# A change to a kernel

A Trainium2 kernel in raw Bass. Each change is traced through the code before it is run; then its result is given, and at the end why.

## The inputs

From the reference program:

~~~python
D_MODEL = 1024
BATCH = 1
SEQ = 256
DEPTH = 4
HEAD_DIM = 128
N_HEADS = D_MODEL // HEAD_DIM
N_DIFF_HEADS = D_MODEL // (2 * HEAD_DIM)
D_FF = 2816
ROPE_THETA = 500000.0
ROT_DIM = HEAD_DIM // 4
Q_BLOCK = 128
N_MIXERS = 3
EPS = 1e-6
NEG = -1e30
SB_NEG = -1e4
N_SB = (DEPTH + 2) // 3
N_DIFF = (DEPTH + 1) // 3
N_FOX = DEPTH // 3
kernel_name = "hybrid_sb_diff_fox_macaron"
F32 = jnp.float32
_drawn_inputs = setup_inputs
def setup_inputs(seed: int = 0) -> dict:
    key = jax.random.key(seed)
    ks = jax.random.split(key, 13)
    D, F = D_MODEL, D_FF
    x = jax.random.normal(ks[0], (BATCH, SEQ, D), F32)
    norm_g = 1.0 + 0.02 * jax.random.normal(ks[1], (DEPTH, 3, D), F32)
    final_g = 1.0 + 0.02 * jax.random.normal(ks[2], (D,), F32)
    ffn_w_gate = jax.random.normal(ks[3], (DEPTH, 2, D, F), F32) * D ** -0.5
    ffn_w_up = jax.random.normal(ks[4], (DEPTH, 2, D, F), F32) * D ** -0.5
    ffn_w_down = jax.random.normal(ks[5], (DEPTH, 2, F, D), F32) * F ** -0.5
    w_qkv = jax.random.normal(ks[6], (DEPTH, D, 3 * D), F32) * D ** -0.5
    w_o = jax.random.normal(ks[7], (DEPTH, D, D), F32) * D ** -0.5
    diff_lambda = 0.1 * jax.random.normal(ks[8], (N_DIFF, 4, HEAD_DIM), F32)
    diff_subln_g = 1.0 + 0.02 * jax.random.normal(ks[9], (N_DIFF, 2 * HEAD_DIM), F32)
    fox_w_f = jax.random.normal(ks[10], (N_FOX, D, N_HEADS), F32) * 0.5 * D ** -0.5
    fox_b_f = 2.0 + 0.1 * jax.random.normal(ks[11], (N_FOX, N_HEADS), F32)
    return {"x": x, "norm_g": norm_g, "final_g": final_g,
            "ffn_w_gate": ffn_w_gate, "ffn_w_up": ffn_w_up, "ffn_w_down": ffn_w_down,
            "w_qkv": w_qkv, "w_o": w_o,
            "diff_lambda": diff_lambda, "diff_subln_g": diff_subln_g,
            "fox_w_f": fox_w_f, "fox_b_f": fox_b_f}
def setup_inputs(seed=0):
    import zlib
    import numpy as np
    out = dict(_drawn_inputs(seed))
    spreads = {}
    factors = {'final_g': 7.805, 'diff_subln_g': 14.876, 'fox_b_f': 31.064, 'fox_w_f': 8.0}
    for name, (base, spread) in spreads.items():
        noise = np.random.default_rng([zlib.crc32(name.encode()), seed]).standard_normal(out[name].shape)
        drawn = base * np.exp(spread * noise) if base else spread * noise
        out[name] = __import__('jax').numpy.asarray(drawn.astype(out[name].dtype))
    for name, factor in factors.items():
        out[name] = (out[name] * factor).astype(out[name].dtype)
    return out
~~~

## The kernel

This version passes the check below. Parts that the changes do not touch are left out, as marked.

~~~python
import math
from contextlib import ExitStack
import numpy as np
import concourse.bass as bass
from concourse import mybir
F32 = mybir.dt.float32
F32R = mybir.dt.float32r
ALU = mybir.AluOpType
ACT = mybir.ActivationFunctionType
AX_X = mybir.AxisListType.X
P = 128
D, T, FF, DEPTH = 1024, 256, 2816, 4
HD = 128
DT = D // P
TB = T // P
COLS = 256
CHUNK = DT * COLS
HALF = CHUNK // 2
UNITS = FF // COLS
SEVEN = 2, 4, 7, 9
PLAIN = [s for s in range(UNITS) if s not in SEVEN and s - 1 not in SEVEN]
PAIRS = D // COLS
FFN_CHUNKS = 3 * UNITS + 3 * len(SEVEN)
ATT_CHUNKS = 4 * PAIRS
CHUNKS = DEPTH * (2 * FFN_CHUNKS + ATT_CHUNKS)
NORMS = 3 * DEPTH + 1
V_BANK = 2, 3, 2, 0
APART = 1, 2, 0, 3
BANKS = 4
HALF_D = D // 2
FIRST_KS = DT // 2
EARLY_LOADS = 20
CONSTS = 5
IDLE_TURNS = 20
IDLE_BETWEEN = 8
RAW = 5
DMA_SCRATCH = 4096
RING = 6
SCALE = HD ** -0.5
EPS = 1e-6
NEG = -1e30
TRI = T + P
ROWS = slice(0, P), slice(P, TRI)
STICK, DIFF, FOX = range(3)
KINDS = [i % 3 for i in range(DEPTH)]
LAM_INIT = 0.8 - 0.6 * math.exp(-0.3 * KINDS.index(DIFF))
ROT = 32
C_ONES, C_IDENT, C_LATER, C_CUM = 0, 128, 256, 384
C_STRICT_T, C_CAUSAL, C_COS, C_SIN = 640, 1024, 1408, 1664
C_END = 1920
HALVES_SWAPPED = [(i + ROT // 2) % ROT for i in range(ROT)]
ATT_ORDER = ([("v", 0), ("v", 1), ("q", 0), ("k", 0), ("v", 2), ("v", 3), ("q", 1), ("k", 1)]
             + [x for j in range(2, PAIRS) for x in (("q", j), ("k", j), ("o", j - 2))]
             + [("o", PAIRS - 2), ("o", PAIRS - 1)])
FORMS = "t3", "t2", "t4"
PARTS = "b11", "t1", "t2", "b21", "t3", "t4", "b22"
def chained(s):
    return s in SEVEN and s - 2 in SEVEN
def pair_order(s):
    if chained(s):
        return [("b11", s), ("t1", s), ("b21", s), ("down", s - 2), ("t2", s), ("b22", s), ("t3", s),
                ("down", s - 1), ("t4", s)]
    return [("b11", s), ("t1", s), ("t2", s), ("b21", s), ("t3", s), ("down", s - 1), ("t4", s), ("b22", s)]
def following(s):
    return SEVEN[SEVEN.index(s) + 1]
def part_count(s, what):
    return [part for part, unit in pair_order(s) if unit == s].index(what) + 1
def block_count(s, which):
    return (("c11", "c22", "c12", "c21") if chained(s) else ("c11", "c22", "c21", "c12")).index(which) + 1
def sum_count(which):
    return ("c22", "c12").index(which) + 1
# ... lines 72 to 83 left out
FFN_ORDER = ffn_order()
# ... lines 85 to 113 left out
SUMS, EXTRA = RAW, RAW + 1
# ... lines 115 to 151 left out
USES, LOADS = plan()
ADD_FROM = [i for i, load in enumerate(LOADS) if load[0] == "b12"]
LAST_SUM = [c for c, use in enumerate(USES) if use[0] == "t1"][-1]
def trunk(nc, stream, x_in, gains, consts, lam_in, subln_in, wf_in, bf_in, final_in, out):
    with ExitStack() as ctx:
        def sb(name, shape, dt=F32):
            return ctx.enter_context(nc.sbuf_tensor(name, shape, dt))
        def sem(name):
            return ctx.enter_context(nc.semaphore(name))
        with ExitStack() as attention_ctx:
            v = attention_ctx.enter_context(nc.sbuf_tensor("v", [P, TB, D], F32))
            q_t = attention_ctx.enter_context(nc.sbuf_tensor("q_t", [P, 2, T], F32))
            k_t = attention_ctx.enter_context(nc.sbuf_tensor("k_t", [P, 2, T], F32))
            w_t = attention_ctx.enter_context(nc.sbuf_tensor("w_t", [P, 2, TRI], F32))
            r_diag = attention_ctx.enter_context(nc.sbuf_tensor("r_diag", [P, T], F32))
# ... lines 167 to 175 left out
        with ExitStack() as form_ctx:
            scratch_r = form_ctx.enter_context(nc.sbuf_tensor("scratch_r", [P, 4, 2 * TRI], F32R))
            wide_r = form_ctx.enter_context(nc.sbuf_tensor("wide_r", [P, DT * TRI], F32R))
# ... lines 179 to 183 left out
        with ExitStack() as cst_ctx:
            cst_r = cst_ctx.enter_context(nc.sbuf_tensor("cst_r", [P, C_END], F32R))
# ... lines 186 to 212 left out
        acc = ctx.enter_context(nc.psum_tensor("acc", [P, 4, 512], F32))
        work = ctx.enter_context(nc.psum_tensor("work", [P, 4, 512], F32))
# ... lines 215 to 290 left out
        cum_dram = nc.dram_tensor("cum_rows", (8, T), F32, kind="Internal").ap()
# ... lines 292 to 294 left out
        def raw_at(place):
            return raw[:, place, :] if place < RAW else extra[:, place - RAW, :]
        def token_sum(i):
            return wide_flat[:, i * HALF_D:(i + 1) * HALF_D]
        S1, S2, S3, S4 = 1, 0, 4, 2
        def token_hi(i):
            if i in (S1, S2):
                at = 0 if i == S1 else 2
                return scratch_r[:, at:at + 2, 2 * T:2 * TRI]
            at = 5 if i == S3 else 3
            return wide_r[:, at * HALF_D:(at + 1) * HALF_D]
        def token_part(i, k):
            at = 0 if i == S1 else 2 if i == S2 else 5 if i == S3 else 3
            if i in (S1, S2):
                hi = scratch_r[:, at + k // 2, 2 * T + k % 2 * P:2 * T + (k % 2 + 1) * P]
            else:
                hi = wide_r[:, at * HALF_D + k * P:at * HALF_D + (k + 1) * P]
            return hi, wide_r[:, i * HALF_D + k * P:i * HALF_D + (k + 1) * P]
        def proj(w, c):
            return w[:, c % RING, :].rearrange("p (k n) -> p k n", k=DT)
        def down(w, c):
            return w[:, c % RING, :].rearrange("p (k n) -> p k n", k=2)
        def x_part(bank):
            return x[:, bank % TB, bank // TB * HALF_D:(bank // TB + 1) * HALF_D]
        def turned(bank):
            return acc[:, bank, :].rearrange("p (d t) -> p d t", d=FIRST_KS)
        def turned_gained(bank):
            return wide_flat[:, bank * HALF_D:(bank + 1) * HALF_D].rearrange("p (d t) -> p d t", d=FIRST_KS)
        def xg_part(part, bank):
            return part[:, bank // TB * FIRST_KS:(bank // TB + 1) * FIRST_KS, bank % TB * P:(bank % TB + 1) * P]
        def banks_of(n):
            return (0, 2, 1, 3) if n == NORMS - 1 else (0, 1, 2, 3)
        def chain_bank(s):
            return 0 if chained(s) else 1
        def seed_bank(s):
            return 1 if chained(s) else 0
        def fifth_copy(s):
            return scratch[:, 3 if chained(s) else 1, 0:2 * T]
        def unit_bank(s, tb):
            return work[:, TB + tb if s == 1 else 1 - tb if chained(s - 2) else tb, :]
        def hidden_bank(s):
            return work[:, 1 if s == 0 else 3 if s - 1 in SEVEN and not chained(s + 1) else 2, :]
        def hidden_source(s):
            return h_first if s == 0 else h_second if chained(s - 2) else h_sb
        def wide_chunk(w, c):
            return w[:, c % RING, :].rearrange("p (k n) -> p k n", k=FIRST_KS)
# ... lines 341 to 365 left out
            def load(i):
                place, free = LOADS[i][4:]
                if free is not None:
                    sp.wait_ge({"lo": lo_ready, "form": form_ready, "pv": pv_psum}[free[0]], free[1])
                done = {EXTRA: b22_loaded, SUMS: sums_loaded}
                sp.dma_start(raw_at(place), stream[i]).then_inc(done[place] if place in done else raw_loaded[place], 16)
# ... lines 372 to 404 left out
            def first_weight_sums(no):
                for p in range(no * len(SEVEN), (no + 1) * len(SEVEN)):
                    pool.wait_ge(sums_loaded, 16 * (p + 1))
                    pool.dma_start(raw_at(SUMS), stream[ADD_FROM[p]], accum_op=ALU.add).then_inc(t1_added, 16)
# ... lines 409 to 411 left out
                nc.gpsimd.tensor_tensor(r_col[:, 1:2], mean[:, 1:2], half_neg[:, 1:2], ALU.pow).then_inc(r_col_ready, 1)
                if n == 3 * KINDS.index(DIFF) + 1:
                    pool.wait_ge(ovar_ready, PAIRS)
                    nc.gpsimd.tensor_tensor(r_apart[:, 0:1], mean_apart[:, 0:1], half_neg[:, 0:1], ALU.pow)
                    nc.gpsimd.tensor_tensor(r_apart[:, 1:2], mean_apart[:, 1:2], half_neg[:, 1:2],
                                            ALU.pow).then_inc(r_apart_ready, 1)
                if n % 3 != 1:
                    pool.wait_ge(r_col_ready, n + 1)
                    nc.gpsimd.tensor_tensor(r_neg[:], r_col[:], minus[:], ALU.mult).then_inc(r_neg_ready, 1)
                    first_weight_sums(n // 3 * 2 + n % 3 // 2)
            for tb in range(TB):
                pool.wait_ge(mean_ready, NORMS + tb)
                nc.gpsimd.tensor_tensor(r_col[:, tb:tb + 1], mean[:, tb:tb + 1], half_neg[:, tb:tb + 1],
                                        ALU.pow).then_inc(r_col_ready, 1)
        @block.scalar
        def _(act):
            split = [0]
            own = [0]
            def own_step():
                own[0] += 1
                act.wait_ge(act_step, own[0])
            def hi(c):
                what, no, j, place, count = USES[c]
                if what == "t1":
                    act.wait_ge(t1_added, 16 * count)
                elif what in FORMS:
                    act.wait_ge(form_ready, (no * len(SEVEN) + SEVEN.index(j)) * len(FORMS) + FORMS.index(what) + 1)
                else:
                    act.wait_ge(b22_loaded if place == EXTRA else raw_loaded[place], 16 * count)
                slot_free(act, c)
                nc.scalar.activation(w_hi[:, c % RING, :], raw_at(place), ACT.Copy).then_inc(hi_ready, 1)
            def first_hi(half):
                if half == 0:
                    act.wait_ge(raw_half_loaded, 16)
                    nc.scalar.activation(w_hi[:, 0, 0:HALF], raw[:, 0, 0:HALF], ACT.Copy).then_inc(hi_half_ready, 1)
                else:
                    act.wait_ge(raw_loaded[0], 16)
                    nc.scalar.activation(w_hi[:, 0, HALF:], raw[:, 0, HALF:], ACT.Copy).then_inc(hi_ready, 1)
                    split[0] = 1
            def split_to(c):
                while split[0] <= min(c, CHUNKS - 1):
                    hi(split[0])
                    split[0] += 1
            def ffn(layer, n, c0, _, f):
                split_to(c0 + (4 if n else 3))
                def hidden_hi(s):
                    u = f * UNITS + s
                    act.wait_ge(h_psum, u + 1)
                    nc.scalar.activation(m_hi[:, u % 2 * 2:u % 2 * 2 + 2, :], halves(hidden_bank(s)),
                                         ACT.Copy).then_inc(h_hi_ready, 1)
                def token_sums_hi():
                    for i, which in enumerate((S3, S1, S2, S4)):
                        act.wait_ge(token_sums_ready, BANKS * f + i + 1)
                        source = halves(token_sum(which)) if which in (S1, S2) else token_sum(which)
                        nc.scalar.activation(token_hi(which), source, ACT.Copy).then_inc(token_hi_ready, 1)
                def silu(s, tb):
                    act.wait_ge(gu_psum, (f * len(PLAIN) + PLAIN.index(s)) * TB + tb + 1)
                    nc.scalar.activation(hidden_source(s)[tb], unit_bank(s, tb)[:, 0:COLS], ACT.Silu,
                                         scale=r_col[:, tb:tb + 1]).then_inc(silu_ready, 1)
                def plain_step(s):
                    if s == 0:
                        act.wait_ge(r_col_ready, n + 1)
                        silu(0, 0)
                        silu(0, 1)
                        split_to(c0 + 5)
                        token_sums_hi()
                        return
                    if s == 1:
                        hidden_hi(0)
                    else:
                        split_to(c0 + FFN_ORDER.index(("down", s - 1)) + 1)
                        hidden_hi(s - 2)
                        hidden_hi(s - 1)
                    q = c0 + FFN_ORDER.index(("b11", s + 1))
                    split_to(q + 1)
                    silu(s, 0)
                    silu(s, 1)
                    split_to(q + 4)
                def pair_step(s):
                    p, q = f * len(SEVEN) + SEVEN.index(s), c0 + FFN_ORDER.index(("b11", s))
                    def seeded():
                        act.wait_ge(part_psum, len(PARTS) * p + part_count(s, "b11"))
                        if chained(s):
                            act.wait_ge(pair_h_ready, 4 * (p - 1) + block_count(s - 2, "c21"))
                        nc.scalar.activation(work[:, seed_bank(s), :], work[:, chain_bank(s), :],
                                             ACT.Copy).then_inc(part_copied, 1)
                    def fifth_copied():
                        act.wait_ge(part_psum, len(PARTS) * p + part_count(s, "t1"))
                        nc.scalar.activation(fifth_copy(s), work[:, 3, :], ACT.Copy).then_inc(part_copied, 1)
                    def sixth_copied():
                        act.wait_ge(part_psum, len(PARTS) * p + part_count(s, "t2"))
                        nc.scalar.activation(first_sum, work[:, chain_bank(s), :], ACT.Copy).then_inc(part_copied, 1)
                    def silu_11():
                        act.wait_ge(part_psum, len(PARTS) * p + part_count(s, "b21"))
                        nc.scalar.activation(first_part[:, 0:COLS], work[:, seed_bank(s), 0:COLS], ACT.Silu,
                                             scale=r_col[:, 0:1]).then_inc(pair_silu_ready, 1)
                    def silu_21():
                        act.wait_ge(part_psum, len(PARTS) * p + part_count(s, "t4"))
                        nc.scalar.activation(pair_h[:], work[:, chain_bank(s), 0:COLS], ACT.Silu,
                                             scale=r_col[:, 1:2]).then_inc(pair_silu_ready, 1)
                    def silu_12():
                        act.wait_ge(r_neg_ready, f + 1)
                        act.wait_ge(pair_sums_ready, 2 * p + sum_count("c12"))
                        nc.scalar.activation(first_sum[:, 0:COLS], first_sum[:, 0:COLS], ACT.Silu,
                                             scale=r_neg[:, 0:1]).then_inc(pair_silu_ready, 1)
                    def silu_22():
                        act.wait_ge(r_neg_ready, f + 1)
                        act.wait_ge(pair_sums_ready, 2 * p + sum_count("c22"))
                        place = fifth_copy(s)[:, 0:COLS]
                        nc.scalar.activation(place, place, ACT.Silu, scale=r_neg[:, 1:2]).then_inc(pair_silu_ready, 1)
                    seeded()
                    if chained(s):
                        hidden_hi(s - 2)
                        split_to(q + 4)
                        fifth_copied()
                        silu_11()
                        hidden_hi(s - 1)
                        split_to(q + 7)
                        sixth_copied()
                        split_to(q + 8)
                        silu_22()
                        silu_12()
                        split_to(q + 9)
                        silu_21()
                        split_to(q + 10)
                        if s == UNITS - 2:
                            hidden_hi(s)
                            hidden_hi(s + 1)
                        return
                    hidden_hi(s - 1)
                    split_to(q + 5)
                    fifth_copied()
                    if s > SEVEN[0]:
                        split_to(q + 6)
                    sixth_copied()
                    split_to(q + 7)
                    silu_11()
                    split_to(q + 8)
                    silu_22()
                    split_to(q + 10)
                    silu_21()
                    split_to(q + 11)
                    silu_12()
                for s in range(UNITS):
                    if s in PLAIN:
                        plain_step(s)
                    elif s in SEVEN:
                        pair_step(s)
                split_to(c0 + FFN_CHUNKS + 3)
            def attention(layer, n, c0, _, kind):
                first = layer * PAIRS
                kind = KINDS[layer]
                def values(j):
                    split_to(c0 + ATT_ORDER.index(("v", j)) + 3)
                    act.wait_ge(v_psum, first + j + 1)
                    if j == 0:
                        act.wait_ge(r_col_ready, n + 1)
                    half, tb = j // TB, j % TB
                    nc.scalar.activation(v[:, tb, half * HALF_D:(half + 1) * HALF_D], work[:, V_BANK[j], :],
                                         ACT.Identity, scale=r_col[:, tb:tb + 1]).then_inc(v_ready, 1)
                act.preload_act_table_set("natural_log_exp_and_others")
                values(0)
                if kind == FOX:
                    act.wait_ge(logits_psum, 1)
                    nc.scalar.activation(logits, work[0:16, 1, :], ACT.Copy).then_inc(logits_copied, 1)
                values(1)
                if layer == 0:
                    act.wait_ge(lam_psum, 1)
                    nc.scalar.activation(lam_e[:], work[:, 3, 0:2], ACT.Exp).then_inc(lam_exp, 1)
                if layer == 0:
                    act.wait_ge(const_loaded, 16 * CONSTS)
                    nc.scalar.activation(wf_hi, wf[:], ACT.Copy).then_inc(wf_hi_ready, 1)
                    nc.scalar.activation(later, cst[:, C_LATER:C_LATER + P], ACT.Copy).then_inc(later_ready, 1)
                if kind == FOX:
                    act.wait_ge(f_ready, 1)
                    nc.scalar.activation(fg[:, 1], fg[:, 0], ACT.Abs).then_inc(act_step, 1)
                    own_step()
                    nc.scalar.activation(fg[:, 1], fg[:, 1], ACT.Exp, scale=-1.0).then_inc(act_step, 1)
                    own_step()
                    nc.scalar.activation(fg[:, 2], fg[:, 1], ACT.Ln, bias=1.0).then_inc(f_ln, 1)
                    split_to(c0 + ATT_ORDER.index(("v", 2)) + 3)
                    act.wait_ge(cum_rows_ready, 1)
                    act.dma_start(cum_dram, cum_rows).then_inc(cum_stored, 16)
                    act.wait_ge(cum_stored, 16)
                    act.dma_start(cum_wide, cum_dram.unsqueeze(0).broadcast_to([P, 2 * PAIRS, T])).then_inc(cum_loaded, 16)
                values(2)
                values(3)
                def weights(b):
                    if kind == STICK:
                        pair = KINDS[:layer].count(STICK) * PAIRS + b - first
                        act.wait_ge(logw_ready, 2 * pair + 1)
                        nc.scalar.activation(w_t[:, 0, :], s_b[:, 0, :], ACT.Exp).then_inc(first_w_ready, 1)
                        act.wait_ge(logw_ready, 2 * pair + 2)
                        nc.scalar.activation(w_t[:, 1, :], s_b[:, 1, :], ACT.Exp).then_inc(w_ready, 1)
                    else:
                        maps = 1 if kind == DIFF else 2
                        act.wait_ge(mixed_psum, b + 1)
                        nc.scalar.activation(w_t[:, 0:maps], attn[:, 0:maps], ACT.Copy).then_inc(w_ready, 1)
                def mix(b):
                    act.wait_ge(pv_psum, b + 1)
                    slot = 2 * (b % 2)
                    if kind != DIFF:
                        nc.scalar.activation(m_hi[:, slot:slot + 2, :], halves(work[:, 0, :]),
                                             ACT.Copy).then_inc(mix_hi_ready, 1)
                        return
                    if b == first + PAIRS - 1:
                        for h in range(2):
                            ins = nc.scalar.activation(m_hi[:, slot + h, :], work[:, 0, h * T:(h + 1) * T],
                                                       ACT.Identity, scale=subln_s[:, h:h + 1])
                        ins.then_inc(mix_hi_ready, 1)
                        act.wait_ge(mix_ready, b + 1)
                        nc.scalar.activation(scratch[:, 2, 0:2 * T], work[:, 0, :], ACT.Square).then_inc(osq_ready, 1)
                        return
                    nc.scalar.activation(head_out, work[:, 0, :], ACT.Copy)
                    nc.scalar.activation(scratch[:, 2, 0:2 * T], work[:, 0, :], ACT.Square).then_inc(osq_ready, 1)
                def sub_norm(b):
                    act.wait_ge(ovar_ready, b - first + 1)
                    nc.scalar.activation(scratch[:, 2, 0:T], scratch[:, 2, 0:T], ACT.Ln).then_inc(act_step, 1)
                    own_step()
                    nc.scalar.activation(scratch[:, 2, 0:T], scratch[:, 2, 0:T], ACT.Exp, scale=-0.5).then_inc(or_ready, 1)
                def sub_norm_split(b):
                    slot = 2 * (b % 2)
                    act.wait_ge(on_ready, b - first + 1)
                    for h in range(2):
                        ins = nc.scalar.activation(m_hi[:, slot + h, :], head_out[:, h * T:(h + 1) * T],
                                                   ACT.Identity, scale=subln_s[:, h:h + 1])
                    ins.then_inc(mix_hi_ready, 1)
                def exponentials(a):
                    act.wait_ge(scores_ready, a + 1)
                    if kind == STICK:
                        nc.scalar.activation(s_b, s_a, ACT.Abs).then_inc(act_step, 1)
                        own_step()
                        nc.scalar.activation(s_b, s_b, ACT.Exp, scale=-1.0).then_inc(act_step, 1)
                        own_step()
                        nc.scalar.activation(s_c, s_b, ACT.Ln, bias=1.0).then_inc(exp_ready, 1)
                        act.wait_ge(stick_ready, KINDS[:layer].count(STICK) * PAIRS + a - first + 1)
                        nc.scalar.activation(s_c_hi, s_c, ACT.Copy).then_inc(stick_hi_ready, 1)
                    else:
                        for h in range(2):
                            for tb, cols in enumerate(ROWS):
                                ins = nc.scalar.activation(s_b[:, h, cols], s_a[:, h, cols], ACT.Exp,
                                                           bias=neg_max[:, h, tb:tb + 1],
                                                           accum_out=row_sum[:, h, tb:tb + 1])
                        ins.then_inc(exp_ready, 1)
                for j in range(PAIRS + 1):
# ... lines 657 to 680 left out
            def gained_hi(n, bank):
                act.wait_ge(turned_ready, BANKS * n + bank + 1)
                nc.scalar.activation(xg_part(xg_hi, bank), turned_gained(bank), ACT.Copy).then_inc(xg_hi_ready, 1)
# ... lines 684 to 711 left out
            for half in range(2):
                part = slice(half * HALF, (half + 1) * HALF)
                act.dma_start(raw[:, 0, part], stream[0, :, part]).then_inc(raw_loaded[0] if half else raw_half_loaded, 16)
            act.wait_ge(const_ready, 1)
            nc.scalar.activation(warm[:], half_neg[:, 0:1], ACT.Silu)
            next_input(0)
            for phase in phases():
                (attention if phase[3] else ffn)(*phase)
                next_input(phase[1] + 1)
        @block.vector
        def _(dve):
            split = [0]
            own = [0]
            def done(ins):
                own[0] += 1
                ins.then_inc(dve_step, 1)
                dve.wait_ge(dve_step, own[0])
            def lo(c):
                place = USES[c][3]
                dve.wait_ge(hi_ready, c + 1)
                nc.vector.tensor_tensor(w_lo[:, c % RING, :], raw_at(place), w_hi[:, c % RING, :].bitcast(F32),
                                        ALU.subtract).then_inc(lo_ready, 1)
            def form(what, q):
                no, j = USES[q][1:3]
                p = no * len(SEVEN) + SEVEN.index(j)
                at = {part: q + i for i, (part, _) in enumerate(pair_order(j))}
                t2, t3, t4, b22 = (raw_at(USES[at[part]][3]) for part in ("t2", "t3", "t4", "b22"))
                if what == "t3":
                    dve.wait_ge(raw_loaded[USES[at["t3"]][3]], 16 * USES[at["t3"]][4])
                    dve.wait_ge(b22_loaded, 16 * (p + 1))
                    ins = nc.vector.tensor_tensor(t3, b22, t3, ALU.add)
                elif what == "t2":
                    dve.wait_ge(form_ready, len(FORMS) * p + 1)
                    dve.wait_ge(lo_ready, at["b11"] + 1)
                    ins = nc.vector.tensor_tensor(t2, t3, t2, ALU.add)
                else:
                    dve.wait_ge(form_ready, len(FORMS) * p + 2)
                    dve.wait_ge(lo_ready, at["b21"] + 1)
                    ins = nc.vector.tensor_tensor(t4, t4, t2, ALU.add)
                ins.then_inc(form_ready, 1)
            def first_lo(half):
                if half == 0:
                    dve.wait_ge(hi_half_ready, 1)
                    nc.vector.tensor_tensor(w_lo[:, 0, 0:HALF], raw[:, 0, 0:HALF], w_hi[:, 0, 0:HALF].bitcast(F32),
                                            ALU.subtract).then_inc(lo_half_ready, 1)
                else:
                    dve.wait_ge(hi_ready, 1)
                    nc.vector.tensor_tensor(w_lo[:, 0, HALF:], raw[:, 0, HALF:], w_hi[:, 0, HALF:].bitcast(F32),
                                            ALU.subtract).then_inc(lo_ready, 1)
                    split[0] = 1
            def split_to(c):
                while split[0] <= min(c, CHUNKS - 1):
                    lo(split[0])
                    split[0] += 1
            def norm_mean(n):
                dve.wait_ge(squares_ready, BANKS * (n + 1))
                nc.vector.scalar_tensor_tensor(out=mean[:], in0=sums[:, 0, :], scalar=EPS, in1=sums[:, 1, :],
                                               op0=ALU.add, op1=ALU.add).then_inc(mean_ready, 1)
            def norm_diag(n):
                dve.wait_ge(r_col_ready, n + 1)
                for tb in range(TB):
                    ins = nc.vector.tensor_scalar(r_diag[:, tb * P:(tb + 1) * P], ident, r_col[:, tb:tb + 1], None,
                                                  ALU.mult)
                ins.then_inc(r_diag_ready, 1)
            def norm_row(layer):
                dve.wait_ge(r_row_psum, layer + 1)
                nc.vector.tensor_copy(r_row[:], acc[:, 1, 0:T]).then_inc(r_row_ready, 1)
            def ffn(layer, n, c0, _, f):
                def hidden_lo(s):
                    u = f * UNITS + s
                    dve.wait_ge(h_hi_ready, u + 1)
                    nc.vector.tensor_tensor(m_lo[:, u % 2 * 2:u % 2 * 2 + 2, :], halves(hidden_bank(s)),
                                            m_hi[:, u % 2 * 2:u % 2 * 2 + 2, :].bitcast(F32),
                                            ALU.subtract).then_inc(h_split, 1)
                def early_token_sums():
                    nc.vector.tensor_tensor(token_sum(S3), token_sum(0), token_sum(1), ALU.subtract).then_inc(token_sums_ready, 1)
                    nc.vector.tensor_tensor(token_sum(S1), token_sum(3), token_sum(1), ALU.subtract).then_inc(token_sums_ready, 1)
                def late_token_sums():
                    dve.wait_ge(token_sums_ready, BANKS * f + 2)
                    nc.vector.scalar_tensor_tensor(out=token_sum(S2), in0=token_sum(S1), scalar=-1.0, in1=token_sum(0),
                                                   op0=ALU.mult, op1=ALU.subtract).then_inc(token_sums_ready, 1)
                    dve.wait_ge(token_sums_ready, BANKS * f + 3)
                    nc.vector.scalar_tensor_tensor(out=token_sum(S4), in0=token_sum(2), scalar=-1.0, in1=token_sum(S2),
                                                   op0=ALU.mult, op1=ALU.subtract).then_inc(token_sums_ready, 1)
                if n == 0:
                    norm_mean(0)
                    early_token_sums()
                split_to(c0 + 2)
                if n:
                    norm_mean(n)
                split_to(c0 + (4 if n else 3))
                def token_sums_lo(parts):
                    for i in parts:
                        which = (S3, S1, S2, S4)[i]
                        dve.wait_ge(token_hi_ready, BANKS * f + i + 1)
                        value, low, high = token_sum(which), wide_r[:, which * HALF_D:(which + 1) * HALF_D], token_hi(which)
                        if which in (S1, S2):
                            value, low = halves(value), halves(low)
                        nc.vector.tensor_tensor(low, value, high.bitcast(F32), ALU.subtract).then_inc(token_lo_ready, 1)
                def gated(s, tb):
                    dve.wait_ge(silu_ready, (f * len(PLAIN) + PLAIN.index(s)) * TB + tb + 1)
                    nc.vector.scalar_tensor_tensor(out=hidden_source(s)[tb], in0=unit_bank(s, tb)[:, COLS:2 * COLS],
                                                   scalar=r_col[:, tb:tb + 1], in1=hidden_source(s)[tb], op0=ALU.mult,
                                                   op1=ALU.mult).then_inc(h_ready, 1)
                def plain_step(s):
                    if s == 0:
                        dve.wait_ge(r_col_ready, n + 1)
                        gated(0, 0)
                        gated(0, 1)
                        if n:
                            early_token_sums()
                        late_token_sums()
                        split_to(c0 + 5)
                        return
                    q = c0 + FFN_ORDER.index(("b11", s + 1))
                    if s == 1:
                        token_sums_lo((0, 1))
                        hidden_lo(0)
                        token_sums_lo((2,))
                    else:
                        split_to(q)
                        hidden_lo(s - 2)
                        hidden_lo(s - 1)
                    form("t3", q)
                    form("t2", q)
                    split_to(q + 1)
                    gated(s, 0)
                    gated(s, 1)
                    split_to(q + 3)
                    if s > 1:
                        form("t4", q)
                    split_to(q + 4)
                    if s > 1:
                        hidden_lo(s)
                    else:
                        form("t4", q)
                def pair_steps(s):
                    p, q = f * len(SEVEN) + SEVEN.index(s), c0 + FFN_ORDER.index(("b11", s))
                    def sum_12():
                        dve.wait_ge(part_copied, 3 * p + 3)
                        dve.wait_ge(part_psum, len(PARTS) * p + part_count(s, "b22"))
                        nc.vector.tensor_tensor(first_sum, work[:, 3, :], first_sum, ALU.add).then_inc(pair_sums_ready, 1)
                    def sum_22():
                        dve.wait_ge(part_copied, 3 * p + 2)
                        dve.wait_ge(part_psum, len(PARTS) * p + part_count(s, "t3"))
                        place = fifth_copy(s)
                        nc.vector.tensor_tensor(place, work[:, chain_bank(s), :], place, ALU.add).then_inc(pair_sums_ready, 1)
                    def gate_11():
                        dve.wait_ge(pair_silu_ready, 4 * p + block_count(s, "c11"))
                        nc.vector.scalar_tensor_tensor(out=first_part[:, 0:COLS], in0=work[:, seed_bank(s), COLS:2 * COLS],
                                                       scalar=r_col[:, 0:1], in1=first_part[:, 0:COLS], op0=ALU.mult,
                                                       op1=ALU.mult).then_inc(pair_h_ready, 1)
                    def gate_21():
                        dve.wait_ge(pair_silu_ready, 4 * p + block_count(s, "c21"))
                        nc.vector.scalar_tensor_tensor(out=pair_h[:], in0=work[:, chain_bank(s), COLS:2 * COLS],
                                                       scalar=r_col[:, 1:2], in1=pair_h[:], op0=ALU.mult,
                                                       op1=ALU.mult).then_inc(pair_h_ready, 1)
                    def gate_12():
                        dve.wait_ge(pair_silu_ready, 4 * p + block_count(s, "c12"))
                        nc.vector.scalar_tensor_tensor(out=first_sum[:, 0:COLS], in0=first_sum[:, COLS:2 * COLS],
                                                       scalar=r_neg[:, 0:1], in1=first_sum[:, 0:COLS], op0=ALU.mult,
                                                       op1=ALU.mult).then_inc(pair_h_ready, 1)
                    def gate_22():
                        dve.wait_ge(pair_silu_ready, 4 * p + block_count(s, "c22"))
                        place = fifth_copy(s)
                        nc.vector.scalar_tensor_tensor(out=place[:, 0:COLS], in0=place[:, COLS:2 * COLS],
                                                       scalar=r_neg[:, 1:2], in1=place[:, 0:COLS], op0=ALU.mult,
                                                       op1=ALU.mult).then_inc(pair_h_ready, 1)
                    def first_of_chain():
                        if s == SEVEN[0]:
                            hidden_lo(s - 1)
                        split_to(q + 5)
                        if s == SEVEN[0]:
                            token_sums_lo((3,))
                        split_to(q + 6)
                        gate_11()
                        sum_22()
                        split_to(q + 7)
                        split_to(q + 8)
                        gate_22()
                        split_to(q + 9)
                        form("t3", q + 8)
                        gate_21()
                        sum_12()
                        form("t2", q + 8)
                        split_to(q + 10)
                        gate_12()
                        hidden_lo(s)
                        split_to(q + 11)
                    def second_of_chain():
                        split_to(q + 4)
                        hidden_lo(s - 1)
                        gate_11()
                        form("t4", q)
                        split_to(q + 8)
                        sum_22()
                        sum_12()
                        gate_22()
                        gate_12()
                        split_to(q + 9)
                        gate_21()
                        split_to(q + 10)
                        if s == UNITS - 2:
                            hidden_lo(s)
                            hidden_lo(s + 1)
                    (second_of_chain if chained(s) else first_of_chain)()
                for s in range(UNITS):
                    if s in PLAIN:
                        plain_step(s)
                    elif s in SEVEN:
                        pair_steps(s)
                split_to(c0 + FFN_CHUNKS + 2)
            def attention(layer, n, c0, _, kind):
                kind = KINDS[layer]
                first = layer * PAIRS
                if layer == 0:
                    dve.wait_ge(const_loaded, 16 * CONSTS)
                split_to(c0 + 2)
                norm_mean(n)
                norm_diag(n)
                split_to(c0 + 3)
                norm_row(layer)
                split_to(c0 + 4)
                if layer == 0:
                    lp = lam_q[:].rearrange("p (a b) -> p a b", b=2)
                    nc.vector.tensor_tensor(lam_p[:], lp[:, :, 0], lp[:, :, 1], ALU.mult).then_inc(lam_in_ready, 1)
                if layer == 0:
                    dve.wait_ge(wf_hi_ready, 1)
                    nc.vector.tensor_tensor(both_parts[:], ident[0:16, 0:8], ident[0:16, 8:16], ALU.add)
                    nc.vector.tensor_tensor(wf_lo, wf[:], wf_hi.bitcast(F32), ALU.subtract).then_inc(wf_ready, 1)
                if kind == DIFF:
                    nc.vector.tensor_scalar(subln_s[:], subln[:], 1.0 - LAM_INIT, None, ALU.mult)
                    dve.wait_ge(lam_exp, 1)
                    done(nc.vector.tensor_tensor(lam[:, 0:1], lam_e[:, 0:1], lam_e[:, 1:2], ALU.subtract))
                    done(nc.vector.tensor_scalar(lam[:, 1:2], lam[:, 0:1], LAM_INIT, None, ALU.add))
                if kind == FOX:
                    dve.wait_ge(f_psum, 1)
                    for tb in range(TB):
                        ins = nc.vector.scalar_tensor_tensor(
                            out=fg[:, 0, tb, :], in0=work[:, 1, tb * 8:(tb + 1) * 8], scalar=r_col[:, tb:tb + 1],
                            in1=bf[:], op0=ALU.mult, op1=ALU.add)
                    ins.then_inc(f_ready, 1)
                    dve.wait_ge(f_ln, 1)
                    nc.vector.scalar_tensor_tensor(out=flat(fg[:, 3]), in0=flat(fg[:, 0]), scalar=0.0,
                                                   in1=flat(fg[:, 2]), op0=ALU.min,
                                                   op1=ALU.subtract).then_inc(logf_ready, 1)
                dve.wait_ge(r_row_ready, layer + 1)
                def forget_cums():
                    dve.wait_ge(cum_psum, 1)
                    nc.vector.tensor_copy(flat(cum_col[:]), work[:, 3, 0:2 * 8])
                    nc.vector.tensor_copy(cum_rows, work[0:8, 3, 2 * 8:2 * 8 + T]).then_inc(cum_rows_ready, 1)
                def forget_bias():
                    by_head = lambda a: a.unsqueeze(1).broadcast_to([P, 2 * PAIRS, a.shape[1]])
                    dve.wait_ge(cum_loaded, 16)
                    nc.vector.tensor_tensor(wide[:, :, 0:P], by_head(causal[:, 0:P]), cum_wide[:, :, 0:P], ALU.subtract)
                    done(nc.vector.tensor_tensor(wide[:, :, P:TRI], by_head(causal[:, P:TRI]), cum_wide, ALU.subtract))
                def scale_qk(dst, bank, count, scale):
                    dve.wait_ge(qk_psum, count)
                    nc.vector.scalar_tensor_tensor(out=dst[:], in0=halves(work[:, bank, :]), scalar=scale,
                                                   in1=both(r_row[:]), op0=ALU.mult,
                                                   op1=ALU.mult).then_inc(rope_in if kind == DIFF else qk_ready, 1)
                def rotate(dst, k):
                    turned = wide[0:ROT, 0:2, 0:T]
                    dve.wait_ge(rope_in, k)
                    done(nc.vector.stream_shuffle(turned, dst[0:ROT], HALVES_SWAPPED))
                    nc.vector.tensor_tensor(dst[0:ROT], dst[0:ROT], both(cos), ALU.mult)
                    done(nc.vector.tensor_tensor(turned, turned, both(sin), ALU.mult))
                    nc.vector.tensor_tensor(dst[0:ROT], dst[0:ROT], turned, ALU.add).then_inc(qk_ready, 1)
                def log_weights(b):
                    dve.wait_ge(mixed_psum, b + 1)
                    for h in range(2):
                        nc.vector.tensor_tensor(s_b[:, h, :], s_a[:, h, :], attn[:, h, :],
                                                ALU.subtract).then_inc(logw_ready, 1)
                def mix(b):
                    slot = 2 * (b % 2)
                    dve.wait_ge(mix_hi_ready, b + 1)
                    nc.vector.tensor_tensor(m_lo[:, slot:slot + 2, :], halves(work[:, 0, :]),
                                            m_hi[:, slot:slot + 2, :].bitcast(F32),
                                            ALU.subtract).then_inc(mix_ready, 1)
                def sub_norm_mean(b):
                    dve.wait_ge(ovar_psum, b - first + 1)
                    nc.vector.tensor_scalar(scratch[:, 2, 0:T], work[:, 3, 0:T], 1.0 / COLS, EPS, ALU.mult,
                                            ALU.add).then_inc(ovar_ready, 1)
                def sub_norm(b):
                    dve.wait_ge(or_ready, b - first + 1)
                    nc.vector.tensor_tensor(halves(head_out), halves(head_out), both(scratch[:, 2, 0:T]),
                                            ALU.mult).then_inc(on_ready, 1)
                def sub_norm_split(b):
                    slot = 2 * (b % 2)
                    dve.wait_ge(mix_hi_ready, b + 1)
                    for h in range(2):
                        ins = nc.vector.scalar_tensor_tensor(
                            out=m_lo[:, slot + h, :], in0=head_out[:, h * T:(h + 1) * T],
                            scalar=subln_s[:, h:h + 1], in1=m_hi[:, slot + h, :].bitcast(F32),
                            op0=ALU.mult, op1=ALU.subtract)
                    ins.then_inc(mix_ready, 1)
                def apart_split(b):
                    slot = 2 * (b % 2)
                    dve.wait_ge(mix_hi_ready, b + 1)
                    for h in range(2):
                        ins = nc.vector.scalar_tensor_tensor(
                            out=m_lo[:, slot + h, :], in0=work[:, 0, h * T:(h + 1) * T],
                            scalar=subln_s[:, h:h + 1], in1=m_hi[:, slot + h, :].bitcast(F32),
                            op0=ALU.mult, op1=ALU.subtract)
                    ins.then_inc(mix_ready, 1)
                def apart_mean():
                    dve.wait_ge(ovar_psum, PAIRS)
                    nc.vector.tensor_scalar(mean_apart[:], work[:, 3, 0:TB], 1.0 / COLS, EPS, ALU.mult,
                                            ALU.add).then_inc(ovar_ready, 1)
                def early_update(i):
                    if i < BANKS - 1:
                        dve.wait_ge(acc_early, i + 1)
                    else:
                        dve.wait_ge(out_used, (layer + 1) * (PAIRS - 1))
                    nc.vector.tensor_tensor(x_part(i), acc[:, i, :], x_part(i), ALU.add).then_inc(x_early, 1)
# ... lines 1027 to 1136 left out
            def gained(n, bank):
                by_row = gain[:, n, bank // TB * FIRST_KS:(bank // TB + 1) * FIRST_KS]
                dve.wait_ge(turned_psum, BANKS * n + bank + 1)
                nc.vector.tensor_tensor(turned_gained(bank), turned(bank),
                                        by_row.unsqueeze(2).broadcast_to([P, FIRST_KS, P]),
                                        ALU.mult).then_inc(turned_ready, 1)
            def gained_lo(n, bank):
                dve.wait_ge(xg_hi_ready, BANKS * n + bank + 1)
                nc.vector.tensor_tensor(xg_part(xg_lo, bank), turned_gained(bank), xg_part(xg_hi, bank).bitcast(F32),
                                        ALU.subtract).then_inc(xg_ready, 1)
# ... lines 1147 to 1186 left out
            def final_mean(tb):
                dve.wait_ge(squares_ready, BANKS * (NORMS - 1) + 2 * tb + 2)
                nc.vector.scalar_tensor_tensor(out=mean[:, tb:tb + 1], in0=sums[:, 0, tb:tb + 1], scalar=EPS,
                                               in1=sums[:, 1, tb:tb + 1], op0=ALU.add,
                                               op1=ALU.add).then_inc(mean_ready, 1)
            def final_output(tb, half):
                dve.wait_ge(r_col_ready, NORMS + tb)
                dve.wait_ge(final_loaded, 16)
                part = x_part(TB * half + tb)
                nc.vector.scalar_tensor_tensor(out=part, in0=part, scalar=r_col[:, tb:tb + 1],
                                               in1=final_gain[:, half * HALF_D:(half + 1) * HALF_D],
                                               op0=ALU.mult, op1=ALU.mult).then_inc(y_ready, 1)
            def final_gained():
                dve.wait_ge(x_updated, BANKS * (NORMS - 1))
                dve.wait_ge(final_loaded, 16)
                nc.vector.tensor_tensor(last_gained, x_part(3), final_gain[:, HALF_D:], ALU.mult).then_inc(last_gained_ready, 1)
# ... lines 1203 to 1209 left out
            def product(dst, a_hi, a_lo, b_hi, b_lo, start, stop, skip=False):
                nc.tensor.matmul(dst, a_hi, b_hi, start=start, stop=False, skip_group_check=skip)
                nc.tensor.matmul(dst, a_hi, b_lo, start=False, stop=False, skip_group_check=skip)
                return nc.tensor.matmul(dst, a_lo, b_hi, start=False, stop=stop, skip_group_check=skip)
            def project(dst, c, col, between=None):
                for k in range(DT):
                    if between is not None and k == DT // 2:
                        between()
                    ins = product(dst, proj(w_hi, c)[:, k, col:col + P], proj(w_lo, c)[:, k, col:col + P],
                                  xg_hi[:, k, :], xg_lo[:, k, :], start=k == 0, stop=k == DT - 1)
                return ins
# ... lines 1221 to 1229 left out
            def contract_pair(c, slot, first, banks=(0, 1, 2, 3)):
                for bank in banks:
                    ins = contract_bank(c, slot, bank, first, False)
                return ins
            def contract_last(c, slot, n):
                for i, bank in enumerate(banks_of(n)):
                    contract_bank(c, slot, bank, False, True).then_inc(acc_ready, 1)
                    if 0 < i < BANKS - 1 and n < NORMS - 1:
                        turn_part(n, i - 1)
# ... lines 1239 to 1246 left out
            def norm_row(layer):
                pe.wait_ge(r_diag_ready, layer + 1)
                nc.tensor.matmul(acc[:, 1, 0:T], ones, r_diag[:], start=True, stop=True).then_inc(r_row_psum, 1)
            def ffn(layer, n, c0, _, f):
                def gate_up(u, tb, c, ks):
                    tokens = slice(tb * P, (tb + 1) * P)
                    for k in ks:
                        ins = product(unit_bank(u, tb), xg_hi[:, k, tokens], xg_lo[:, k, tokens],
                                      wide_chunk(w_hi, c)[:, k % FIRST_KS, :], wide_chunk(w_lo, c)[:, k % FIRST_KS, :],
                                      start=k == 0, stop=k == DT - 1)
                    return ins
                top, bottom = range(FIRST_KS), range(FIRST_KS, DT)
                def gate_up_hi(u, tb, c, ks):
                    for k in ks:
                        nc.tensor.matmul(unit_bank(u, tb), xg_hi[:, k, tb * P:(tb + 1) * P],
                                         wide_chunk(w_hi, c)[:, k % FIRST_KS, :], start=k == 0, stop=False)
# ... lines 1263 to 1311 left out
                def quarter(bank, part, c, first, last):
                    pe.wait_ge(lo_ready, c + 1)
                    for k in range(FIRST_KS):
                        a_hi, a_lo = part(k)
                        ins = product(work[:, bank, :], a_hi, a_lo, wide_chunk(w_hi, c)[:, k, :], wide_chunk(w_lo, c)[:, k, :],
                                      start=first and k == 0, stop=last and k == FIRST_KS - 1, skip=True)
                    ins.then_inc(part_psum, 1)
# ... lines 1319 to 1424 left out
                def unit_down(s, banks=(0, 1, 2, 3)):
                    u, c = f * UNITS + s, c0 + FFN_ORDER.index(("down", s))
                    pe.wait_ge(lo_ready, c + 1)
                    pe.wait_ge(h_split, u + 1)
                    return contract_pair(c, u % 2 * 2, s == 0, banks)
                def last_down():
                    u, c = f * UNITS + UNITS - 1, c0 + FFN_CHUNKS - 1
                    pe.wait_ge(lo_ready, c + 1)
                    pe.wait_ge(h_split, u + 1)
                    contract_last(c, u % 2 * 2, n + 1)
# ... lines 1435 to 1469 left out
                def lambda_sums():
                    pe.wait_ge(lam_in_ready, 1)
                    nc.tensor.matmul(work[:, 3, 0:2], ones, lam_p[:], start=True, stop=True).then_inc(lam_psum, 1)
                def forget_logits(part):
                    for k in range(part * FIRST_KS, (part + 1) * FIRST_KS):
                        ins = nc.tensor.matmul(halves(work[0:16, 1, :]), wf_parts[:, k, :], xg[:, :, k, :],
                                               start=k == 0, stop=k == DT - 1)
                    if part:
                        ins.then_inc(logits_psum, 1)
# ... lines 1479 to 1486 left out
                def head_projection(c, bank, h, between=None):
                    pe.wait_ge(lo_ready, c + 1)
                    ins = project(work[:, bank, h * T:(h + 1) * T], c, h * P, between)
                    if h:
                        ins.then_inc(qk_psum, 1)
# ... lines 1492 to 1541 left out
                def output_squares(j):
                    pe.wait_ge(osq_ready, j)
                    nc.tensor.matmul(work[:, 3, 0:T], ones, scratch[:, 2, 0:T], start=True, stop=False)
                    nc.tensor.matmul(work[:, 3, 0:T], ones, scratch[:, 2, T:2 * T], start=False,
                                     stop=True).then_inc(ovar_psum, 1)
# ... lines 1547 to 1608 left out
                    def first_values():
                        pe.wait_ge(rope_in, 2 * j + 1)
                        weighted_values(b)
# ... lines 1612 to 1657 left out
def kernel(x, norm_g, final_g, ffn_w_gate, ffn_w_up, ffn_w_down, w_qkv, w_o,
# ... lines 1659 to 1701 left out
    args = [nc.dram_tensor(f"{name}_dram", arr.shape, F32, kind="ExternalInput").ap() for name, arr in arrays.items()]
    out = nc.dram_tensor("out_dram", (P, TB, D), F32, kind="ExternalOutput").ap()
# ... lines 1704 to 1707 left out
~~~

## The check

Each version is built for the chip and then run in the instruction-level simulator with its race detector on. The run must end, and the outputs must be finite and agree with the reference within bounds. A version can fail by a data race, a semaphore race, a deadlock, NaN or inf, wrong values, a read of memory that it has not written, or a refusal by the build. The simulator fills memory that was never written with NaN and refuses most reads of bytes that still belong to an earlier tile. The race detector takes semaphore waits and drains, with what follows from them, as order. Queue order serves between TensorE's matmuls and transposes, except in the row-tile case below; on another engine it does not order a compute instruction's write after an earlier compute instruction's read, whatever the distance. It also counts as data races, when nothing orders them, two engines on one PSUM bank and 32-partition quadrant, reads included; two matmuls from different row tiles of one tiling mode into one bank and quadrant; and two Pool instructions in which different Q7 cores both read or both write the same 16 partitions, the cores being counted from each operand's start partition. A wait on an engine's compute instruction covers its earlier compute instructions. Most reads of SBUF or PSUM bytes last written under another tensor's name are refused, padding included.

## Change 1, to the kernel above

~~~diff
--- before.py
+++ after.py
@@ -529,11 +529,11 @@
                         split_to(q + 7)
                         sixth_copied()
                         split_to(q + 8)
+                        split_to(q + 9)
                         silu_22()
                         silu_12()
-                        split_to(q + 9)
+                        split_to(q + 10)
                         silu_21()
-                        split_to(q + 10)
                         if s == UNITS - 2:
                             hidden_hi(s)
                             hidden_hi(s + 1)
@@ -829,7 +829,7 @@
                         hidden_lo(0)
                         token_sums_lo((2,))
                     else:
-                        split_to(q)
+                        split_to(q - 1)
                         hidden_lo(s - 2)
                         hidden_lo(s - 1)
                     form("t3", q)
@@ -893,8 +893,8 @@
                         form("t3", q + 8)
                         gate_21()
                         sum_12()
+                        split_to(q + 10)
                         form("t2", q + 8)
-                        split_to(q + 10)
                         gate_12()
                         hidden_lo(s)
                         split_to(q + 11)
~~~

### Trace

1. The hunks, in order.
 - Hunk 1, scalar engine, chained branch of `pair_step` (s = 4 and 9): `split_to(q + 9)` moves ahead of `silu_22()` and `silu_12()`, and `split_to(q + 10)` ahead of `silu_21()`. It touches `w_hi` slots (q+9) % 6 and (q+10) % 6, `hi_ready`, and the waits inside `hi`.
 - Hunk 2, vector engine, `plain_step` for s > 1 (only s = 6): `split_to(q)` becomes `split_to(q - 1)`. It touches `w_lo`, `lo_ready` and the following `form` calls.
 - Hunk 3, vector engine, `first_of_chain` (s = 2 and 7): `split_to(q + 10)` moves ahead of `form("t2", q + 8)`.

2. Positions are needed. `ffn_order` is left out, but counts pin it. `FFN_CHUNKS` = 33 + 12 = 45. Units 0 and 1 with down 0 take 5 chunks. Pair 2 takes 8 (seven parts and down 1), pair 4 takes 9, pair 7 takes 8, pair 9 takes 9, and the closing downs 9 and 10 take 2. That is 41, so 4 remain: two gate/up chunks of unit 6, down 4 and down 5. Hence q2 = c0+5, q4 = c0+13, q7 = c0+26 = q4+13, q9 = c0+34. The passing `form("t3", q + 8)` agrees with q4 = q2+8.

3. Hunk 1: could the earlier high splits close a cycle? For s = 4, `hi(q+9)` needs its raw load and the slot last used by chunk q+3, which is down 2. `hi(q+10)` needs the slot of q+4, which is t2. On the printed part order both precede t3 at q+6, and `silu_22` already depends on t3 through `sum_22`. No printed line makes down 2 or t2 depend on `silu_22`. `slot_free` and the load plan are left out, so the raw release cannot be read fully; nothing printed makes this hunk fail. No operand changes, and the three activations keep their own waits.

4. Hunk 3, s = 2: can `lo(q+10)` wait for something behind it? It waits `hi_ready` for chunk q+10. On the scalar queue `split_to(q + 10)` stands before `silu_21()`, and `gate_21()`, already earlier on the vector queue, waits for that silu. So chunk q+10's high part is issued and complete before the moved line. `form t2` then waits `lo_ready` of `at["b11"] + 1` = q+9, which `split_to(q + 8)` supplied, and for its t3 form, issued just before. The next t2 split on the scalar side comes in the following `pair_step`. This one closes.

5. Hunk 2, s = 6: does `form` still get its count? Here q = q7 = c0+26. The vector queue arrives from `second_of_chain` for s = 4, whose last call is `split_to(q + 10)`, that is c0+23. The new line `split_to(q - 1)` runs `lo` for chunks c0+24 and c0+25 and stops. `lo_ready`, incremented once per chunk by `.then_inc(lo_ready, 1)`, can reach c0+26.

6. Next come `hidden_lo(4)`, `hidden_lo(5)`, then `form("t3", q)`. It waits for raw loads and `b22_loaded`, not for the low split of b11. Then `form("t2", q)` executes `dve.wait_ge(lo_ready, at["b11"] + 1)`. `pair_order(7)` begins with b11, so `at["b11"]` = q = c0+26, and the wait asks for c0+27.

7. Who can supply the missing increment? Only `lo` (and `first_lo` for chunk 0) among printed lines increments `lo_ready`, and both run on the vector engine. `lo(c0+26)` is issued by `split_to(q + 1)`, the line after `form("t2", q)`, on the same queue. The Trainium skill states that the vector queue is strict FIFO, so that later instruction cannot pass the blocked one.

8. Could another order of the four gap chunks rescue it? Unit 6's two gate/up chunks must come before pair 7, so q7 is at least q4+11, while the earlier split ends at q4+10. `split_to(q - 1)` never covers q in any such order, so lo(q) is always missing.

9. Does s = 1 share the fault? It takes the other branch; at s = 0 `split_to(c0 + 5)` already ran `lo` for q2 = c0+5, so its `form("t2", q)` is satisfied. The fault begins at s = 6 of the first FFN phase.

10. Weighing: hunks 1 and 3 show no failure in the printed lines. Hunk 2 makes the vector engine wait on its own later instruction in the first FFN phase, on every schedule. With `lo` stopped, the tensor engine's `lo_ready` waits stop too. The forecast is a hang.

Verdict before the run: it deadlocks (chance of passing: 3 in 100).

### Result

The version deadlocked.

~~~text
DeadlockException: Deadlock detected!
simulate(): machine quiescent with 12 timeline(s) still parked — deadlock:
  Core 0: DVE waits for an instruction of its own.
  Core 0: DVE is stuck at I-3739 (TensorTensor, kernel.py:746): lo_ready (Sem112) is 26 and must be >= 27. DVE I-3741 (TensorTensor, kernel.py:732) would add 1, but comes 1 instruction after this wait, on the same engine; 397 more instructions would add to it.
  Core 0: SP is stuck at I-110 (DMACopy, kernel.py:371): lo_ready (Sem112) is 26 and must be >= 28. DVE I-3741 (TensorTensor, kernel.py:732) would add 1, but comes 1 instruction after I-3739, where DVE is stuck; 397 more instructions would add to it.
  Core 0: PL is stuck at I-803 (DMACopy, kernel.py:408): sums_loaded (Sem129) is 48 and must be >= 64. SP I-110 (DMACopy, kernel.py:371) would add 16, but SP is stuck at it; 28 more instructions would add to it.
  Core 
~~~

## Trying a fix

Steps 5 to 7 found this: the DVE line's 26 is c0+26 with c0 = 0, and its 27 is the b11 wait in `form("t2", q)`. Supplying `split_to(q)` after the two `hidden_lo` calls keeps their earlier place; the SP and PL lines are followers.

~~~diff
--- before.py
+++ after.py
@@ -833,4 +833,5 @@
                         hidden_lo(s - 2)
                         hidden_lo(s - 1)
+                        split_to(q)
                     form("t3", q)
                     form("t2", q)
~~~

`lo(q)` now stands before both forms, so `lo_ready` can reach q + 1 and the b11 wait of `form("t2", q)` closes in every FFN phase. The failed run had already passed both `hidden_lo` calls without it, and its scalar order is unchanged. The other printed forms have their splits ahead of them. What remains is a fault hidden later, around pair 9 or the move in `first_of_chain`, through the left-out load plan; that looks unlikely. Chance of passing: 90 in 100.

The patched version passed the check.

The run confirms that `lo(q)` ahead of the b11 wait ends the deadlock, in the simulator; the patched version was not run on a chip. The patch cures the fault. It keeps both `hidden_lo` calls ahead of the split of chunk q, and gives up only the part of hunk 2 that left this chunk until after the forms. By the printed lines the call could also stand between the two forms, because `form("t3", q)` does not wait on `lo_ready`. Hunks 1 and 3 passed together with it, but no run tested either alone.

## Why change 1 failed

The rule comes from the code: a wait on an in-order queue cannot be met by an increment behind it on that queue. Before the change `split_to(q)` stood in front of both forms and supplied the count that `form("t2", q)` waits for.

A chip would be harmed too: the Trainium skill's PSUM page calls the vector engine's queue strict FIFO, and its page on debugging hangs lists an unsatisfiable set of semaphore waits as a cause of hangs.

The trace in hindsight. Steps 5 to 7 decided it and hold, and step 8 shows that no order of the gap chunks changes the result. Step 2 inferred `ffn_order` from counts, and step 3 rested on `slot_free` and `plan`, both left out. The doubt in step 3 is settled for the simulator only: the patched version keeps the scalar reordering and the moved `split_to(q + 10)`.

To carry over. When a split or loop bound is lowered on an in-order engine queue, compare the count it now leaves with every wait on that semaphore before the next increment on the same queue. Here `form("t2", q)` needed the chunk that `split_to(q - 1)` left out.
